# A change to a kernel

A Trainium2 kernel in raw Bass. Each change is traced through the code before it is run; then its result is given, and at the end why.

## The inputs

From the reference program:

~~~python
D_MODEL = 1024
BATCH = 1
SEQ = 256
DEPTH = 2
N_MIXERS = 2
Q_BLOCK = 128
ROPE_THETA = 10000.0
NORM_EPS = 1e-6
DIFF_HEAD_DIM = 64
DIFF_HEADS = D_MODEL // (2 * DIFF_HEAD_DIM)
DIFF_QK_WIDTH = DIFF_HEADS * 2 * DIFF_HEAD_DIM
DIFF_V_DIM = 2 * DIFF_HEAD_DIM
DIFF_V_WIDTH = DIFF_HEADS * DIFF_V_DIM
MLA_NOPE = 128
MLA_ROPE = 64
MLA_QK_DIM = MLA_NOPE + MLA_ROPE
MLA_V = 128
MLA_HEADS = D_MODEL // MLA_V
MLA_Q_LORA = 3 * D_MODEL // 8
MLA_KV_LORA = D_MODEL // 4
MLA_A_WIDTH = MLA_Q_LORA + MLA_KV_LORA + MLA_ROPE
N_GROUPS = 8
EXPERTS_PER_GROUP = 8
N_EXPERTS = N_GROUPS * EXPERTS_PER_GROUP
TOP_K = 2
EXPERT_FF = D_MODEL // 4
DEPTH_2 = 1
HEAD_DIM = 64
N_HEADS_SWA = D_MODEL // (2 * HEAD_DIM)
N_KV_SWA = max(1, N_HEADS_SWA // 4)
N_HEADS_FOX = D_MODEL // (2 * HEAD_DIM)
WINDOW = 128
BLOCK = 128
D_FF = ((8 * D_MODEL // 3 + 127) // 128) * 128
CONV_WIDTH = 3
EPS = 1e-6
NEG = -1e30
Q_A = N_HEADS_SWA * HEAD_DIM
KV_A = N_KV_SWA * HEAD_DIM
F_B = N_HEADS_FOX
def setup_inputs(seed=0):
    out = dict(first_inputs(seed))
    for name, value in second_inputs(seed + 1).items():
        if name != "x":
            out[name + "_2"] = value
    return out
def setup_inputs(seed=0):
    import zlib
    import numpy as np
    out = dict(_drawn_inputs(seed))
    spreads = {}
    factors = {'diff_lambda_k2': 4.106,
     'mla_q_a_norm': 5.603,
     'mla_kv_a_norm': 2.992,
     'mla_q_norm': 7.694,
     'mla_k_norm': 5.313,
     'moe_b_group': 3.882,
     'moe_b_expert': 3.93,
     'b_ada_2': 3.371,
     'g_attn_2': 7.717,
     'b_f_2': 3.42,
     'sinks_2': 170.309,
     'g_mlp_2': 4.803,
     'conv_b_2': 8.0}
    for name, (base, spread) in spreads.items():
        noise = np.random.default_rng([zlib.crc32(name.encode()), seed]).standard_normal(out[name].shape)
        drawn = base * np.exp(spread * noise) if base else spread * noise
        out[name] = __import__('jax').numpy.asarray(drawn.astype(out[name].dtype))
    for name, factor in factors.items():
        out[name] = (out[name] * factor).astype(out[name].dtype)
    return out
~~~

## The kernel

This version passes the check below. Parts that the changes do not touch are left out, as marked.

~~~python
import math
from contextlib import ExitStack
import numpy as np
import concourse.bass as bass
from concourse import mybir
ALU = mybir.AluOpType
ACT = mybir.ActivationFunctionType
F32 = mybir.dt.float32
I32 = mybir.dt.int32
AX = mybir.AxisListType.X
P = 128
S = 256
TT = S // P
D = 1024
DC = D // P
# ... lines 16 to 18 left out
NB = 512
RING = 12
UNIT = 2048
# ... lines 22 to 36 left out
HEADS = 8
ROT = 64
MLA_Q, MLA_KV, MLA_QK, NOPE = 384, 256, 192, 128
# ... lines 40 to 44 left out
class Kind:
    def __init__(self, experts, cap):
        self.experts, self.cap, self.step = experts, cap, experts * (cap + 1)
# ... lines 48 to 73 left out
    diagonal, earlier = np.where(k <= q, q - k, FAR), np.where(q + P - k < WINDOW, q + P - k, FAR)
    dist = np.concatenate([diagonal, earlier, diagonal], 1)
    before = (np.arange(P)[:, None] < np.arange(P)[None, :]).astype(np.float32)
# ... lines 77 to 81 left out
def build(nc, t, out):
    with ExitStack() as ctx:
        def sb(name, shape, dt=F32):
            return ctx.enter_context(nc.sbuf_tensor(name, shape, dt))
        class Signal:
            def __init__(self, handle, base=0):
                self.sem, self.base = handle, base
# ... lines 89 to 93 left out
        def shared(kind, total):
            if kind not in counted_up:
                counted_up[kind] = [ctx.enter_context(nc.semaphore(kind)), 0]
            signal = Signal(*counted_up[kind])
            counted_up[kind][1] += total
            return signal
# ... lines 100 to 103 left out
        A = sb("A", [P, 8192])
# ... lines 105 to 113 left out
        ident, ones, before = at["ident"], at["ones"], at["before"]
# ... lines 115 to 139 left out
        modrow = sb("modrow", [P, NB])
# ... lines 141 to 143 left out
        bank = [ctx.enter_context(nc.psum_tensor(f"bank{i}", [P, NB], F32)) for i in range(8)]
# ... lines 145 to 147 left out
        unit_done = sem("unit_done")
        dve_step, pool_step = sem("dve_step"), sem("pool_step")
        class Steps:
            def __init__(self, signal):
                self.count_sem, self.n, self.eng = signal, 0, None
# ... lines 153 to 164 left out
        def plan(view, src):
            cursor[0] += 1
            return take((cursor[0] - 1) % RING, view, src)
        def plan_experts():
            base = len(units)
            from_ring = [(cursor[0] + k) % RING for k in range(RING)]
            first = [RING + 2, RING + 3, RING, RING + 1] + from_ring[0:11] + [RING + 4, RING + 5, RING + 6, from_ring[11]]
# ... lines 172 to 176 left out
        def slot(u):
            s = units[u][2]
            if s < RING:
                return ring[:, s, :]
            s -= RING
            return BC[:, s * UNIT:(s + 1) * UNIT] if s < IN_BC else A[:, (s - IN_BC) * UNIT:(s - IN_BC + 1) * UNIT]
        def load_unit(sp, u):
            view, src, s, nth, earlier = units[u]
            if earlier is not None:
                sp.wait_ge(*unit_done(earlier + 1))
            sp.dma_start(view(slot(u)), src).then_inc(unit_full[s].sem, 16)
# ... lines 188 to 191 left out
        def norm_stage(tile_ready, gain, shift=None, extra=(), late_root=False):
            st = Stage()
# ... lines 194 to 276 left out
        def keep_warm(pe, b, width, times=1):
            for _ in range(times):
                nc.tensor.matmul(bank[b][:, 0:width], ident, konst[:, P:P + width], start=True, stop=True)
        class OutStage:
            def __init__(self, blocks, add_to, heads_norm=None, gain=None):
                self.blocks, self.add_to, self.heads_norm, self.gain = blocks, add_to, heads_norm, gain
                self.summed, self.added = shared("block_summed", 2), shared("block_added", 2 * TT)
                self.turned = shared("turn_done", 4)
                self.out_v, self.out_a = shared("turn_out_v", TT), shared("turn_out_a", TT)
# ... lines 286 to 320 left out
            def product(self, pe, n):
                for u, view, cn, _ in self.blocks[n][1]:
# ... lines 323 to 328 left out
                    i.then_inc(unit_done.sem, 1)
            def add(self, dve, tt, n):
                if tt == 0:
                    dve.wait_ge(*self.summed(n + 1))
                else:
                    dve.wait_ge(*unit_done(self.blocks[n][1][-1][0] + 1))
                self.add_to(tt, n, bank[2 * (1 - tt) + n][:, :]).then_inc(self.added.sem, 1)
            def ready(self, eng, tt):
                eng.wait_ge(*self.added(2 * (tt + 1)))
            def tensor(self, pe, i, heads_ready):
                if self.heads_norm:
                    if i == HEADS - 1:
                        self.turn_heads(pe, 0, 0, heads_ready)
                    if i == HEADS + 2:
                        self.turn_heads(pe, 0, 1, heads_ready)
                    counts = (2, 2, 0, 2, 2, 2, 1, 1)
                else:
                    if i == HEADS:
                        self.turn_heads(pe, 0, 0, heads_ready)
                        self.turn_heads(pe, 0, 1, heads_ready)
                    counts = (0, 2, 2, 2, 2, 2, 2, 2)
                if i >= HEADS:
                    self.pieces(pe, sum(counts[:i - HEADS]), sum(counts[:i - HEADS + 1]))
                if i == 2 * HEADS - 1:
                    self.turn_heads(pe, 1, 0, heads_ready)
                    self.left = sum(counts)
# ... lines 355 to 357 left out
            def scalar(self, act, i):
                if i == (HEADS - 1 if self.heads_norm else HEADS):
                    self.evac_heads(act, 0, 0)
                if i == 2 * HEADS - 1:
                    self.evac_heads(act, 1, 0)
# ... lines 363 to 376 left out
        def project_stage(name, ready, lhs, blocks, evac, fold=None, sbanks=(0, 1, 2, 3), turn_next=None, parted=None):
            st = Stage()
            copied = shared("product_copied", TT * len(blocks))
# ... lines 380 to 383 left out
            def tensor(pe):
                for n, (w, parts) in enumerate(blocks):
                    if n >= 2:
                        pe.wait_ge(*copied(2 * (n - 1)))
                    total = sum(p[2] for p in parts)
                    for tiles in ([(0,), (1,)] if n == 0 else [(0, 1)]):
                        if n == 0:
                            ready(pe, tiles[0])
                        seen = 0
                        for u, view, cn, keep in parts:
                            split = parted if parted and n == 0 and tiles[0] == 0 and seen == 0 else None
                            if split:
                                pe.wait_ge(*split(16))
                            else:
                                unit_here(pe, u)
                            for tt in tiles:
                                for c in range(cn):
                                    if split and c == cn // 2:
                                        unit_here(pe, u)
                                    if turn_next and n == 0 and tt == 0 and seen + c == total - 2:
                                        turn_next(pe)
                                    i = nc.tensor.matmul(ps(n, tt)[:, 0:w], lhs(seen + c, tt), view(slot(u))[:, c, :],
                                                         start=(seen + c == 0), stop=(seen + c == total - 1))
                            seen += cn
                            if tiles[-1] == 1:
                                i.then_inc((unit_done if not keep else kept[0]).sem, 1)
# ... lines 410 to 416 left out
            def block_ready(eng, n):
                if n in kept_of:
                    eng.wait_ge(*kept[0](kept_of[n]))
                else:
                    eng.wait_ge(*unit_done(last_unit(n) + 1))
            def drain(eng):
                for n, (w, parts) in enumerate(blocks):
                    block_ready(eng, n)
                    for tt in range(TT):
                        evac(eng, n, tt, ps(n, tt)[:, 0:w]).then_inc(copied.sem, 1)
                    if fold:
                        fold(eng, n)
            st.tensor, st.drain, st.copied = tensor, drain, copied
            return st
        def square_units(w, ncols, order="(p c)", kc=DC, per=4, col0=0, nb=NB):
            src = w.rearrange("(p c) n -> p c n", c=kc) if order == "(p c)" else w.rearrange("(c p) n -> p c n", p=P)
            blocks = []
            for n0 in range(0, ncols, nb):
                wd = min(nb, ncols - n0)
                parts = []
                for c0 in range(0, kc, per):
                    cn = min(per, kc - c0)
                    def view(a, wd=wd, cn=cn):
                        return a[:, 0:cn * wd].rearrange("p (c n) -> p c n", c=cn)
                    u = plan(view, src[:, c0:c0 + cn, col0 + n0:col0 + n0 + wd])
                    parts.append((u, view, cn, False))
                blocks.append((wd, parts))
            return blocks
        def turn_stage(name, ready, jobs, scalar_only=False, fill_ready=None, banks=(4, 5),
                       beside=None):
            st = Stage()
            fills = [jobs[i:i + 2] for i in range(0, len(jobs), 2)]
            by_scalar = [scalar_only or f % 2 == 1 for f in range(len(fills))]
            turned, out_v, out_a = (shared("turn_done", len(fills)), shared("turn_out_v", by_scalar.count(False)),
                                    shared("turn_out_a", by_scalar.count(True)))
            def left(eng, f):
                (eng.wait_ge(*(out_a if by_scalar[f] else out_v)(by_scalar[0:f + 1].count(by_scalar[f]))))
            def tensor(pe):
                ready(pe)
                for f, fill in enumerate(fills):
                    if beside:
                        beside(pe, f)
                    if f >= len(banks):
                        left(pe, f - len(banks))
                    if fill_ready:
                        fill_ready(pe, f)
                    for k, (src, w, dst, scale) in enumerate(fill):
                        for tt in range(TT):
                            i = nc.tensor.transpose(bank[banks[f % len(banks)]][0:w, k * S + tt * P:k * S + (tt + 1) * P],
                                                    src(tt), ident)
                    i.then_inc(turned.sem, 1)
            def evac(eng, scalar):
                for f, fill in enumerate(fills):
# ... lines 470 to 472 left out
                    for k, (src, w, dst, scale) in enumerate(fill):
                        ps = bank[banks[f % len(banks)]][0:w, k * S:(k + 1) * S]
                        if scalar and scale is not None:
                            i = nc.scalar.activation(dst, ps, ACT.Identity, scale=scale)
                        elif scalar:
                            i = nc.scalar.activation(dst, ps, ACT.Copy)
                        elif scale is not None:
                            i = nc.vector.tensor_scalar(dst, ps, scale, None, ALU.mult)
                        else:
                            i = nc.vector.tensor_copy(dst, ps)
                    i.then_inc((out_a if scalar else out_v).sem, 1)
            def vector(dve):
                evac(dve, False)
            def scalar(act):
                evac(act, True)
# ... lines 488 to 494 stand in the diff
                            turned_in=pT, heads_ready=None, beside=None):
            st = Stage()
            items = TT * HEADS
            maps = len(heads[0][0])
            outs = 1 if mix else maps
            scored, masked, maxed = (shared("head_scored", maps * items), shared("head_masked", maps * items),
                                     shared("head_maxed", TT * sink))
            exped, mixed, turned = (shared("head_exped", items), shared("head_mixed", items if mix else 0),
                                    shared("head_turned", items))
            copied, summed, stored = (shared("head_copied", items), shared("head_summed", items),
                                      shared("head_stored", items))
# ... lines 506 to 513 left out
            def tensor(pe):
                ready(pe)
                def score(i):
# ... lines 517 to 519 left out
                    if beside:
                        beside.keys_ready(pe, i)
                    for m in range(maps):
                        pairs = heads[h][0][m]
# ... lines 524 to 527 left out
                def turn(i):
                    tt, h, w = place(i)
                    pe.wait_ge(*(mixed if mix else exped)(i + 1))
                    if i >= 1:
                        pe.wait_ge(*copied(i))
                    for m in range(outs):
                        for j in range(tt + 1):
                            x = nc.tensor.transpose(turn_bank[:, m * w + j * P:m * w + (j + 1) * P],
                                                    SC[:, i % 3, m, j * P:(j + 1) * P], ident)
                    x.then_inc(turned.sem, 1)
                def sum_v(i):
                    tt, h, w = place(i)
                    pe.wait_ge(*copied(i + 1))
                    if i >= 1:
                        pe.wait_ge(*stored(i))
                    dv_w = P // outs
                    for m in range(outs):
                        for j in range(tt + 1):
                            x = nc.tensor.matmul(out_bank[:, m * dv_w:(m + 1) * dv_w],
                                                 turned_p[:, i % 3, m * w + j * P:m * w + (j + 1) * P], heads[h][1](j, m),
# ... lines 548 to 550 left out
                    score(i)
                if filler:
                    filler.tensor(pe, 0)
                if beside:
                    beside.tensor(pe, 0)
                for i in range(items):
                    turn(i)
                    if i + ahead < items:
# ... lines 559 to 565 stand in the diff
                    out.tensor(pe, i, heads_out)
                    sum_v(i)
                out.tensor_end(pe, heads_out)
            def heads_out(eng, tt, g):
                if heads_ready:
                    heads_ready(eng, tt, g)
                else:
                    eng.wait_ge(*stored(HEADS * tt + 4 * g + 4))
            def vector(dve):
# ... lines 575 to 590 left out
                def weigh(i):
# ... lines 592 to 595 left out
                    if i >= 3:
                        dve.wait_ge(*stored(i - 2))
                    dv.done(nc.vector.reciprocal(rden[:, i % 3, 0:maps], den[:, i % 3, 0:maps]))
                    if mix:
# ... lines 600 to 605 left out
                def store(i):
# ... lines 607 to 615 left out
                    x.then_inc(stored.sem, 1)
# ... lines 617 to 631 left out
            def scalar(act):
                def exps(i):
                    tt, h, w = place(i)
                    if h < sink:
                        act.wait_ge(*maxed(sink * tt + h + 1))
                    for m in range(maps):
                        if h >= sink:
                            act.wait_ge(*masked(maps * i + m + 1))
                        x = nc.scalar.activation(SC[:, i % 3, m, 0:w], SC[:, i % 3, m, 0:w], ACT.Exp, scale=-1.0,
                                                 bias=nmax[:, i % 3, m:m + 1], accum_out=den[:, i % 3, m:m + 1])
                    if h < sink:
                        x = nc.scalar.activation(dsink[:, i % 3, :], dsink[:, i % 3, :], ACT.Exp)
                    x.then_inc(exped.sem, 1)
                def copy(i):
                    tt, h, w = place(i)
                    act.wait_ge(*turned(i + 1))
                    if i >= 3:
                        act.wait_ge(*summed(i - 2))
                    nc.scalar.activation(turned_p[:, i % 3, 0:outs * w], turn_bank[:, 0:outs * w],
                                         ACT.Copy).then_inc(copied.sem, 1)
                exps(0)
                exps(1)
                for i in range(items):
                    copy(i)
                    if i + 2 < items:
                        exps(i + 2)
                    if filler and i < HEADS:
                        filler.scalar(act, i)
                    if beside:
                        beside.scalar(act, i)
                    if squares and i >= 1:
                        act.wait_ge(*stored(i))
                        squares(act, i - 1)
                    out.scalar(act, i)
                if squares:
                    act.wait_ge(*stored(items))
                    squares(act, items - 1)
            def done(eng):
                eng.wait_ge(*stored(items))
# ... lines 671 to 712 left out
        first = sem("first")
# ... lines 714 to 723 left out
        n1 = norm_stage(lambda eng, tt: eng.wait_ge(*x_in[tt](16 * (2 - tt))), gains[:, 0, 0, :], extra=[(first, N_FIRST)],
# ... lines 725 to 762 left out
        p1_sq, p1_ss, p1_rs = shared("head_sq", 8), shared("head_ss", 8), shared("head_rs", 8)
        sq1 = hn[:, 0, :].rearrange("p (b n) -> p b n", b=2)
        rot1 = hn[:, 1, :].rearrange("p (b n) -> p b n", b=2)
        def square_qk(act, n):
            if n >= 4:
                return
            for tt in range(TT):
                j = 2 * n + tt
                act.wait_ge(*p1.copied(j + 1))
                if j >= 2:
                    act.wait_ge(*p1_ss(j - 1))
                nc.scalar.activation(sq1[:, j % 2, :], qk_rows[:, tt, n * NB:(n + 1) * NB], ACT.Square).then_inc(p1_sq.sem, 1)
# ... lines 775 to 785 left out
        def rope_vector(dve):
            for n in range(4):
                for tt in range(TT):
                    j = 2 * n + tt
                    x = qk_rows[:, tt, n * NB:(n + 1) * NB].rearrange("p (g d) -> p g d", d=ROT)
# ... lines 791 to 805 left out
                po.done(nc.gpsimd.tensor_scalar(stat[:, 96:104], stat[:, a:a + 8], 1.0 / ROT, EPS, ALU.mult, ALU.add))
                nc.gpsimd.tensor_tensor(stat[:, b:b + 8], stat[:, 96:104], half[:, 0:8], ALU.pow).then_inc(p1_rs.sem, 1)
        qkT = BC[:, 0:8192].rearrange("p (j s) -> p j s", s=S)
        jobs = []
        for h in range(HEADS):
            for qk in range(2):
                jobs.append((lambda tt, c0=qk * D + h * P: qk_rows[:, tt, c0:c0 + P], P, qkT[:, 2 * h + qk, :], None))
        def t1_ready(pe):
# ... lines 814 to 831 stand in the diff
                        pe.wait_ge(*self.copied(g - self.g0))
# ... lines 833 to 839 stand in the diff
                    if c < DC - 1:
                        continue
                    j = g - self.g0
                    act.wait_ge(*unit_done(u + 1))
                    if g > 0:
                        act.wait_ge(*self.stored(16 * j))
                    nc.scalar.activation(modrow[:, :], self.bank[:, :], ACT.Copy).then_inc(self.copied.sem, 1)
                    act.wait_ge(*self.copied(j + 1))
                    act.dma_start(mod_dram[g * UNIT:(g + 1) * UNIT].rearrange("(q n) -> q n", q=4),
                                  modrow[0:P:32, :]).then_inc(self.stored.sem, 16)
            def bank_read(self, eng):
# ... lines 851 to 863 stand in the diff
                a, b = m * ROT, (m + 1) * ROT
                return [(lambda tt: qkT[a:b, 2 * h, tt * P:(tt + 1) * P], lambda k0, k1: qkT[a:b, 2 * h + 1, k0:k1])]
            return [part(0), part(1)], lambda kt, m: v_rows[:, kt, h * P:(h + 1) * P]
        n_sq, n_rs, n_out = shared("sum_sq", TT * HEADS), shared("sum_rs", TT * HEADS), shared("sum_out", 4)
        sub_sq = BC[:, 9728:9728 + 2 * P].rearrange("p (t d) -> p t d", t=2)
        def a1_ready(pe):
            t1.ready(pe)
            pe.wait_ge(*set_up(1))
            pe.wait_ge(*p1.copied(12))
        def causal_bias(i, m, dve):
# ... lines 874 to 880 left out
        def sub_norm(dve, tt, g):
            first = HEADS * tt + 4 * g
            dve.wait_ge(*n_rs(first + 4))
            o = hn[:, tt, 4 * g * P:(4 * g + 4) * P].rearrange("p (h d) -> p h d", d=P)
            nc.vector.tensor_tensor(o, o, stat[:, 80 + first:84 + first].unsqueeze(2).broadcast_to([P, 4, P]),
# ... lines 886 to 892 left out
        def add_x(tt, n, ps):
            xs = X[:, tt, n * NB:(n + 1) * NB]
# ... lines 895 to 897 left out
        o1 = OutStage(square_units(t["diff_w_out"][0], D, order="(c p)"), add_x, sub_norm, subln)
        a1 = attention_stage("a1", a1_ready, [diff_head(h) for h in range(HEADS)], ROT ** -0.5, causal_bias, o1,
                             filler=cond1, mix=True, squares=sub_squares,
                             heads_ready=lambda eng, tt, g: eng.wait_ge(*n_out(2 * tt + g + 1)))
        def moe(layer, name, x_ready, x_free, rows_free, slots_free, filler, after_norm=None):
            st = Stage()
            nrm = norm_stage(x_ready, gains[:, 1, layer, :], late_root=True)
            st.norm = nrm
            gain = gains[:, 1, layer, :]
            table_in, logits, gexp, gexp_in = (shared("table_in", 48), shared("logits", 1), shared("gexp", 2),
                                               shared("gexp_in", 1))
            picked, counted, ranked = shared("picked", 1), shared("counted", 2), shared("ranked", 1)
            rank_spread, ordered = shared("rank_spread", 1), shared("ordered", 1)
            diagonal, replicated, overflow = shared("diagonal", 1), shared("replicated", 1), shared("overflow", 1)
            one_hot, gathered = shared("one_hot", BLOCKS), shared("gathered", 2 * BLOCKS)
            tokens_v, tokens_a = shared("tokens_v", BLOCKS), shared("tokens_a", BLOCKS)
            exped, hid_ready, h_turned = (shared("gate_exped", BLOCKS), shared("hid_ready", BLOCKS),
# ... lines 915 to 990 left out
            def tensor(pe):
# ... lines 992 to 1060 left out
                def block(b, m, kind, following, i=None):
                    n, u0 = kind.experts, base + m
                    def here(u):
                        s, nth = units[u][2:4]
                        pe.wait_ge(*unit_full[s](16 * nth if i is None else i * (16 * LOOPED) + 16 * nth))
# ... lines 1066 to 1068 left out
                    for part in range(2):
                        for q in range(n):
                            here(u0 + part * n + q)
                        next(g).then_inc(unit_done.sem, n)
# ... lines 1073 to 1094 left out
                    next(g).then_inc(unit_done.sem, n)
# ... lines 1096 to 1151 left out
            def vector(dve):
# ... lines 1153 to 1266 left out
                def block(b, m, kind, following, i=None):
# ... lines 1268 to 1272 left out
                    if following is not None:
# ... lines 1274 to 1277 left out
                        make_hot(pair_iota if following is PAIR else quad_iota, col_now, P, wait).then_inc(one_hot.sem, 1)
# ... lines 1279 to 1290 left out
                    else:
                        wait(nc.vector.tensor_scalar(row_now, pair_row if kind is PAIR else quad_row, float(first_col(b)),
# ... lines 1293 to 1297 left out
                    nc.vector.tensor_copy(yrow[:, 0:NB], SIDE[0][:, :]).then_inc(rows_v.sem, 1)
# ... lines 1299 to 1303 left out
                with dve.If(over > 0):
# ... lines 1305 to 1324 left out
                    with dve.Fori(0, E) as e:
                        with dve.Fori(0, WINDOWS) as k:
# ... lines 1327 to 1343 left out
                            nc.vector.tensor_copy(f_rows_at[:, NB:D], SIDE[1][0:CAP, :]).then_inc(f_rows.sem, 1)
            def scalar(act):
                for tt in range(TT):
                    act.wait_ge(*nrm.rooted(tt + 1))
                    nc.scalar.activation(tokens_by_channel[:, tt, :, :], X[:, tt, :].rearrange("p (j c) -> p c j", c=DC),
                                         ACT.Copy, scale=nrm.rstd[:, tt:tt + 1]).then_inc(hn_ready.sem, 1)
                act.wait_ge(*gexp_in(1))
                nc.scalar.activation(g_dist, g_dist, ACT.Exp).then_inc(gexp.sem, 1)
                nc.scalar.activation(e_dist, e_dist, ACT.Exp).then_inc(gexp.sem, 1)
                nc.scalar.activation(stat[:, 9:10], half[:, 0:1], ACT.Copy).then_inc(f_down.sem, 1)
                def tokens(b):
                    act.wait_ge(*gathered(2 * b + 2))
                    for c in range(4, DC):
                        i = nc.scalar.activation(xg[:, c, :], TOKENS[1][:, (c - 4) * P:(c - 3) * P], ACT.Identity,
                                                 scale=gain[:, c:c + 1])
                    i.then_inc(tokens_a.sem, 1)
                def copy_hidden(rows):
                    return nc.scalar.activation(hidT[:, :, 0:rows],
                                                HID[:, 0:2 * P].rearrange("p (c n) -> p c n", c=2)[:, :, 0:rows], ACT.Copy)
                def block(b, m, kind, following, i=None):
                    act.wait_ge(*after_gates(m, kind))
                    nc.scalar.activation(eb[:, 0, :], GATE[:, 0:FF], ACT.Exp, scale=-1.0).then_inc(exped.sem, 1)
                    if i is None and b == 0:
                        filler.scalar(act, 7)
                    act.wait_ge(*h_turned(b + 1))
                    copy_hidden(P).then_inc(hT_ready.sem, 1)
                    if following is not None:
                        tokens(b + 1)
                    act.wait_ge(*after_down(m, kind))
                    nc.scalar.activation(yrow[:, NB:D], SIDE[1][:, :], ACT.Copy).then_inc(rows_a.sem, 1)
                tokens(0)
                first_blocks(block)
                with act.Fori(0, QUADS - 1) as i:
                    block(i + 3, i * 12 + 24, QUAD, QUAD, i)
                block(BLOCKS - 1, 3 * E - 12, QUAD, None)
                act.wait_ge(*overflow(1))
                over = act.value_load(over_i[0:1, 0:1], min_val=0, max_val=S)
                with act.If(over > 0):
                    with act.Fori(0, E * WINDOWS) as n:
                        act.wait_ge(*f_up(n + 1))
                        nc.scalar.activation(eb[0:CAP, 0, :], GATE[0:CAP, 0:FF], ACT.Exp, scale=-1.0).then_inc(f_exp.sem, 1)
                        act.wait_ge(*f_turned(n + 1))
                        copy_hidden(CAP).then_inc(f_hT.sem, 1)
            def sync(sp):
                def load(m, w, expert, i=None):
                    u = base + m
                    s, earlier = units[u][2], units[u][4]
                    if earlier is not None:
                        sp.wait_ge(*unit_done(earlier + 1 if i is None else i * (12 * PER) + (earlier + 1)))
                    expert_src = w[bass.ds(expert, 1), :, :].rearrange("e (p c) n -> p (e c n)", p=P)
                    sp.dma_start(slot(u), expert_src).then_inc(unit_full[s].sem, 16)
# ... lines 1395 to 1460 left out
        n2 = norm_stage(m1.ready, gains[:, 0, 1, :], late_root=True)
        A_WIDTH = MLA_Q + MLA_KV + ROT
        def copy_a(eng, n, tt, ps):
            n2.have_root(eng)
            return nc.scalar.activation(hn[:, tt, n * NB:n * NB + ps.shape[1]], ps, ACT.Copy, scale=n2.rstd[:, tt:tt + 1])
        pe_zeroed = sem("pe_zeroed")
        a_sq, a_rs = shared("sum_sq", 4), shared("sum_rs", 2)
        a_parts = [(0, MLA_Q), (MLA_Q, MLA_Q + MLA_KV)]
        def latent_scalar(act, k):
            a, b = a_parts[k]
            act.wait_ge(*pa.copied(2 * k + 2))
# ... lines 1472 to 1474 left out
        pa = project_stage("pa", n2.tile, hT_lhs, square_units(t["mla_w_a"][0], A_WIDTH), copy_a, latent_scalar,
# ... lines 1476 to 1484 left out
        t3 = turn_stage("t3", lambda pe: pe.wait_ge(*pa.copied(2)),
# ... lines 1486 to 1488 left out
                        fill_ready=lambda pe, f: pe.wait_ge(*pa.copied(2 if f == 0 else 4)))
        q_l = A[:, 0:3072].rearrange("p (t h d) -> p t h d", t=TT, h=HEADS)
        k_l = A[:, 3072:6144].rearrange("p (t h d) -> p t h d", t=TT, h=HEADS)
        v_l = A[:, 6144:8192].rearrange("p (t h d) -> p t h d", t=TT, h=HEADS)
        def copy_q(eng, n, tt, ps):
            eng.wait_ge(*a_rs(1))
            return nc.scalar.activation(q_l[:, tt, 2 * n:2 * n + 2, :], ps.rearrange("p (h d) -> p h d", h=2), ACT.Copy,
                                        scale=stat[:, 448 + tt:449 + tt])
        def copy_kv(eng, n, tt, ps):
# ... lines 1498 to 1500 left out
            nc.scalar.activation(k_l[:, tt, 2 * n:2 * n + 2, 0:NOPE], kv[:, :, 0:NOPE], ACT.Copy, scale=r)
            return nc.scalar.activation(v_l[:, tt, 2 * n:2 * n + 2, :], kv[:, :, NOPE:], ACT.Copy, scale=r)
        pq = project_stage("pq", lambda pe, tt: t3.ready(pe), lambda c, tt: cT[:, c, tt * P:(tt + 1) * P],
                           square_units(t["mla_w_qb"][0], 1536, kc=3, per=3, nb=2 * MLA_QK), copy_q,
                           lambda act, n: heads_scalar(act, (2 * n, 2 * n + 1)))
        kv_src = t["mla_w_kvb"][0].rearrange("(p c) n -> p c n", c=2)
        kv_blocks = []
        for n in range(2):
            u = plan(lambda a: a.rearrange("p (c n) -> p c n", c=2), kv_src[:, :, n * 1024:(n + 1) * 1024])
            for hf in range(2):
                kv_blocks.append((NB, [(u, lambda a, hf=hf: a.rearrange("p (c n) -> p c n", c=2)[:, :, hf * NB:(hf + 1) * NB],
# ... lines 1512 to 1517 stand in the diff
                   for n in range(4) for tt in range(TT)]
        L_HEADS = 2
        l_spare = (hn[:, :, :].rearrange("p t d -> p (t d)"), hT[:, :, :].rearrange("p c s -> p (c s)"))
        def l_squares(j):
            return l_spare[j % 2][:, 0:L_HEADS * MLA_QK].rearrange("p (h d) -> p h d", h=L_HEADS)
        def heads_scalar(act, items):
            for j in items:
                x, qk, tt = l_items[j]
                act.wait_ge(*l_pe(2))
                act.wait_ge(*(pkv if qk else pq).copied(j % 8 // 2 * 2 + 2))
# ... lines 1528 to 1530 left out
        pkv = project_stage("pkv", q_left, lambda c, tt: cT[:, 3 + c, tt * P:(tt + 1) * P], kv_blocks, copy_kv,
                            lambda act, n: heads_scalar(act, (8 + 2 * n, 9 + 2 * n)))
        def heads_gpsimd(pool):
            for j in range(len(l_items)):
# ... lines 1535 to 1537 left out
                po.done(nc.gpsimd.tensor_scalar(mean, stat[:, a:a + n], 1.0 / MLA_QK, EPS, ALU.mult, ALU.add))
                nc.gpsimd.tensor_tensor(stat[:, b:b + n], mean, half[:, 0:n], ALU.pow).then_inc(l_rs.sem, 1)
        def heads_vector(dve):
            for tt in range(TT):
                nc.vector.tensor_copy(k_l[:, tt, :, NOPE:], hn[:, tt, MLA_Q + MLA_KV:A_WIDTH].unsqueeze(1)
# ... lines 1543 to 1564 left out
        peT = BC[:, 16 * S:32 * S].rearrange("p (h k s) -> p h k s", h=HEADS, k=2)
        def l_turn(name, x, k, **how):
            jobs = []
            for h in range(HEADS):
                jobs.append((lambda tt, h=h: x[:, tt, h, 0:NOPE], P, nopeT[:, h, k, :], mla_gain[:, 5 + k:6 + k]))
                jobs.append((lambda tt, h=h: x[:, tt, h, NOPE:], ROT, peT[0:ROT, h, k, :], None))
            return turn_stage(name, lambda pe: pe.wait_ge(*l_qk(8 * k + 8)), jobs, **how)
        def condition(pe, first, last):
# ... lines 1573 to 1588 stand in the diff
            nc.gpsimd.memset(BC[ROT:P, 16 * S:32 * S], 0.0).then_inc(pe_zeroed.sem, 1)
        def l_turned(pe):
            pe.wait_ge(*pe_zeroed(1))
            t4q.ready(pe)
            t4k.ready(pe)
        def latent_head(h):
# ... lines 1595 to 1620 stand in the diff
        MOD = (0, 1, 3, 4)
        def conditioning_gpsimd(pool):
            cond3.ready(pool)
            for k, m in enumerate(MOD):
                pool.dma_start(modc[:, k, :], mod_dram[m * D:(m + 1) * D].rearrange("(p c) -> p c", c=DC)
                               ).then_inc(mod_in.sem, 16)
                pool.dma_start(b_cols[:, k, :], t["b_ada_2"][m * D:(m + 1) * D].rearrange("(p c) -> p c", c=DC)
                               ).then_inc(mod_in.sem, 16)
# ... lines 1629 to 1636 left out
        n3 = norm_stage(m2.ready, modc[:, 1, :], shift=modc[:, 0, :], extra=[(mod_ready, 1)])
# ... lines 1638 to 1642 left out
        def z_unit(col):
            return plan(wide_unit, in_src[:, :, col:col + 2 * P])
        z_blocks = square_units(t["w_in_2"], 264, col0=VB + 2 * P)
        z_blocks.append((2 * P, [(z_unit(VB), wide_unit, DC, False)]))
        kv_unit = z_unit(KA)
        z_blocks.append((P, [(kv_unit, lambda a: wide_unit(a)[:, :, P:], DC, True)]))
        z_at = (VB + 2 * P, VB, VA)
        def copy_z(eng, n, tt, ps):
            return nc.scalar.activation(z[:, tt, z_at[n]:z_at[n] + ps.shape[1]], ps, ACT.Copy)
# ... lines 1652 to 1660 left out
        def channel_block(pe, f, b):
            u = turned_units[f]
            unit_here(pe, u)
            w = wide_unit(slot(u))
# ... lines 1665 to 1667 left out
            if f == 0 or b == 1:
                i.then_inc(unit_done.sem, 1)
        def channels_tensor(pe):
            for f in range(5):
                if f < 4:
                    pe.wait_ge(*pz.copied(4 if f < 2 else 6))
# ... lines 1674 to 1680 left out
            def tensor(self, pe, i):
                if i < 4:
                    f = 5 + i // 2
                    if i % 2 == 0:
                        z_left(pe, f - 4 if f == 5 else 4)
                    channel_block(pe, f, i % 2)
                elif i < HEADS:
                    keep_warm(pe, 3, 2 * P)
            def scalar(self, act, i):
                if i == 0:
                    channels_evac(act, 5)
# ... lines 1692 to 1700 left out
        def channels_evac(eng, f):
            eng.wait_ge(*unit_done(turned_units[f] + 1))
# ... lines 1703 to 1729 left out
        def forget_vector(dve):
            dve.wait_ge(*pz.copied(2))
# ... lines 1732 to 1776 left out
        def z_ready(pe):
            pe.wait_ge(*pz.copied(6))
# ... lines 1779 to 1781 left out
        SWA_PAIRS = HEADS // 2
        def head_pair(h):
            k0 = h // 2 if h < SWA_PAIRS else 2 + h - SWA_PAIRS
# ... lines 1785 to 1822 left out
        def gate_gpsimd(pool, k):
            m = (2, 5)[k]
            pool.dma_start(gate_rows[k], mod_dram[m * D:(m + 1) * D].partition_broadcast(P)).then_inc(gate_in[k].sem, 16)
            pool.dma_start(gate_bias[k], t["b_ada_2"][m * D:(m + 1) * D].partition_broadcast(P)).then_inc(gate_in[k].sem, 16)
# ... lines 1827 to 1868 left out
        def mlp_tensor(pe):
# ... lines 1870 to 1889 left out
            for n in range(2 * PAIRS):
# ... lines 1891 to 1896 left out
                i.then_inc(unit_done.sem, 1)
# ... lines 1898 to 1912 left out
        def mlp_scalar(act):
            for j in range(PAIRS):
                for h in range(2):
                    n = 2 * j + h
                    act.wait_ge(*unit_done(up_units[j][h] + 1))
                    if j >= 2:
                        act.wait_ge(*raw_used(n - 3))
                    nc.scalar.activation(raw[:, j % 2, h, :], bank[n % 4][:, :], ACT.Copy).then_inc(raw_copied.sem, 1)
# ... lines 1921 to 1959 left out
        last_sq, last_rs, result = shared("sum_sq", 2), shared("sum_rs", 2), sem("result")
# ... lines 1961 to 2014 left out
        def _(act):
            act.dma_start(ident, t["constants"][:, 0:P]).then_inc(x_in[0].sem, 16)
# ... lines 2017 to 2029 left out
            pkv.drain(act)
# ... lines 2031 to 2045 left out
        def _(dve):
            dv.eng = dve
            nc.vector.memset(pT[:, 0:NB], 0.0).then_inc(cleared.sem, 1)
# ... lines 2049 to 2060 left out
            t4k.vector(dve)
            a2.vector(dve)
            close_vector_late(dve, o2, m2.norm)
# ... lines 2064 to 2072 left out
        def _(pe):
            pe.wait_ge(*cleared(1))
            def multiply_cleared():
                nc.tensor.matmul(bank[3][:, :], pT[:, 0:P], pT[:, 0:NB], start=True, stop=True)
# ... lines 2077 to 2081 left out
            t1.tensor(pe)
            a1.tensor(pe)
            close_tensor(pe, o1, m1.norm)
            m1.tensor(pe)
            close_tensor_short(pe, m1, n2)
            pa.tensor(pe)
            t3.tensor(pe)
            pq.tensor(pe)
# ... lines 2090 to 2096 stand in the diff
            close_tensor_short(pe, m2, n3)
            pz.tensor(pe)
            channels_tensor(pe)
            a3.tensor(pe)
            close_tensor(pe, o3, n4)
            mlp_tensor(pe)
INPUTS = ["x", "attn_norm", "ffn_norm", "diff_w_in", "diff_q_norm", "diff_k_norm", "diff_lambda_q1",
          "diff_lambda_k1", "diff_lambda_q2", "diff_lambda_k2", "diff_subln", "diff_w_out", "mla_w_a",
          "mla_q_a_norm", "mla_kv_a_norm", "mla_w_qb", "mla_w_kvb", "mla_q_norm", "mla_k_norm", "mla_w_out",
# ... lines 2106 to 2108 left out
def kernel(**inputs):
# ... lines 2110 to 2120 left out
    out = nc.dram_tensor("out_0", (1, S, D), F32, kind="ExternalOutput").ap()
# ... lines 2122 to 2124 left out
~~~

## The check

Each version is built for the chip and then run in the instruction-level simulator with its race detector on. The run must end, and the outputs must be finite and agree with the reference within bounds. A version can fail by a data race, a semaphore race, a deadlock, NaN or inf, wrong values, a read of memory that it has not written, or a refusal by the build. The simulator fills memory that was never written with NaN and refuses most reads of bytes that still belong to an earlier tile. The race detector takes semaphore waits and drains, with what follows from them, as order. Queue order serves between TensorE's matmuls and transposes, except in the row-tile case below; on another engine it does not order a compute instruction's write after an earlier compute instruction's read, whatever the distance. It also counts as data races, when nothing orders them, two engines on one PSUM bank and 32-partition quadrant, reads included; two matmuls from different row tiles of one tiling mode into one bank and quadrant; and two Pool instructions in which different Q7 cores both read or both write the same 16 partitions, the cores being counted from each operand's start partition. A wait on an engine's compute instruction covers its earlier compute instructions. Most reads of SBUF or PSUM bytes last written under another tensor's name are refused, padding included.

## Change 1, to the kernel above

~~~diff
--- before.py
+++ after.py
@@ -488,7 +488,7 @@
             def done(eng):
                 eng.wait_ge(*out_v(by_scalar.count(False)))
                 eng.wait_ge(*out_a(by_scalar.count(True)))
-            st.tensor, st.vector, st.scalar, st.ready = tensor, vector, scalar, done
+            st.tensor, st.vector, st.scalar, st.ready, st.left = tensor, vector, scalar, done, left
             return st
         SC = BC[:, 8192:8192 + 6 * S].rearrange("p (b m s) -> p b m s", b=3, m=2)
         def attention_stage(name, ready, heads, scale, bias, out, filler=None, mix=False, sink=0, squares=None,
@@ -559,7 +559,7 @@
                         score(i + ahead)
                     if filler and i + 1 < HEADS:
                         filler.tensor(pe, i + 1)
-                    if filler and i == (HEADS + 2 if mix else HEADS):
+                    if filler and i == HEADS + 2:
                         filler.bank_read(pe)
                     if beside:
                         beside.tensor(pe, i + 1)
@@ -814,18 +814,30 @@
             pe.wait_ge(*p1_qk(1))
         t1 = turn_stage("t1", t1_ready, jobs)
         class Conditioning:
-            def __init__(self, g0, g1, heads, at_bank):
-                self.bank = bank[at_bank]
+            def __init__(self, g0, g1, heads, at_bank, first=DC):
+                self.bank = self.early_bank = bank[at_bank]
                 w = t["w_ada_2"].rearrange("(p c) n -> p c n", c=DC)
                 total = g1 - g0
                 self.jobs = [[] for _ in range(heads)]
                 self.copied = shared("mod_copied", total)
+                self.carried, self.first = shared("mod_carried", int(first < DC)), first
                 self.stored = shared("mod_stored", 16 * total)
                 self.total, self.g0 = total, g0
-                for k in range(total * DC):
-                    g, c = g0 + k // DC, k % DC
-                    u = plan(lambda a: a, w[:, c, g * UNIT:(g + 1) * UNIT])
-                    self.jobs[k * heads // (total * DC)].append((g, c, u))
+                def plan_units(k0, k1):
+                    for k in range(k0, k1):
+                        g, c = g0 + k // DC, k % DC
+                        u = plan(lambda a: a, w[:, c, g * UNIT:(g + 1) * UNIT])
+                        self.jobs[k * heads // (total * DC)].append((g, c, u))
+                plan_units(0, total * DC if first == DC else first)
+                self.plan_rest = lambda: plan_units(first, DC)
+            def carry_over(self, pe, to_bank):
+                pe.wait_ge(*self.carried(1))
+                self.bank = to_bank
+                nc.tensor.matmul(to_bank[:, :], ident, modrow[:, :], start=True, stop=False)
+            def carry(self, act):
+                act.wait_ge(*unit_done(self.jobs[self.first - 1][-1][2] + 1))
+                act.wait_ge(*self.stored(0))
+                nc.scalar.activation(modrow[:, :], self.early_bank[:, :], ACT.Copy).then_inc(self.carried.sem, 1)
             def tensor(self, pe, h):
                 for g, c, u in self.jobs[h]:
                     if c == 0 and g > self.g0:
@@ -833,7 +845,7 @@
                     unit_here(pe, u)
                     for q in range(4):
                         i = nc.tensor.matmul(self.bank[32 * q:32 * q + 32, :], cond_c[:, c:c + 1].broadcast_to([P, 32]),
-                                             slot(u)[:, q * NB:(q + 1) * NB], start=(c == 0), stop=(c == DC - 1))
+                                             slot(u)[:, q * NB:(q + 1) * NB], start=(c == 0), stop=(c in (self.first - 1, DC - 1)))
                     i.then_inc(unit_done.sem, 1)
             def scalar(self, act, h):
                 for g, c, u in self.jobs[h]:
@@ -851,13 +863,6 @@
                 eng.wait_ge(*self.copied(self.total))
             def ready(self, eng):
                 eng.wait_ge(*self.stored(16 * self.total))
-        class KeepWarm:
-            def tensor(self, pe, h):
-                keep_warm(pe, 1, NB)
-            def bank_read(self, pe):
-                pass
-            def scalar(self, act, h):
-                pass
         cond1 = Conditioning(0, 1, HEADS, 3)
         def diff_head(h):
             def part(m):
@@ -1512,6 +1517,15 @@
                                         2, hf == 0)]))
         def q_left(pe, tt):
             pe.wait_ge(*pq.copied(8))
+        cond3 = Conditioning(2, 3, 8, 7, first=5)
+        class Carried:
+            def tensor(self, pe, i):
+                pass
+            def bank_read(self, pe):
+                pe.wait_ge(*cond3.carried(1))
+            def scalar(self, act, i):
+                if i == 3:
+                    cond3.carry(act)
         l_sq, l_ss, l_rs = shared("head_sq", 16), shared("head_ss", 16), shared("head_rs", 16)
         l_pe, l_qk = sem("l_pe"), sem("l_qk")
         l_items = [(x[:, tt, 2 * n:2 * n + 2, :], qk, tt) for qk, x in enumerate((q_l, k_l))
@@ -1573,16 +1587,15 @@
             for h in range(first, last):
                 cond3.tensor(pe, h)
         def beside_queries(pe, f):
-            if f == 2:
-                pe.wait_ge(*pkv.copied(8))
-                condition(pe, 0, 4)
+            if f == 3:
+                condition(pe, 0, 3)
+            if f == 6:
+                condition(pe, 3, 4)
         def beside_keys(pe, f):
-            if f == 0:
-                condition(pe, 4, 6)
-            if f == 2:
-                t4q.ready(pe)
-        t4q = l_turn("t4q", q_l, 0, scalar_only=True, beside=beside_queries)
-        t4k = l_turn("t4k", k_l, 1, banks=(6, 7, 4, 5), beside=beside_keys)
+            if f < 3:
+                t4q.left(pe, 5 + f)
+        t4q = l_turn("t4q", q_l, 0, scalar_only=True, banks=(4, 5, 6), beside=beside_queries)
+        t4k = l_turn("t4k", k_l, 1, banks=(6, 4, 5), beside=beside_keys)
         def rotary_zero_gpsimd(pool):
             m1.ready(pool, 1)
             pool.wait_ge(*n2.rooted(TT))
@@ -1595,26 +1608,30 @@
             pairs = [(lambda tt, x=x: x[:, h, 0, tt * P:(tt + 1) * P], lambda k0, k1, x=x: x[:, h, 1, k0:k1])
                      for x in (nopeT, peT)]
             return [pairs], lambda kt, m: v_l[:, kt, h, :]
-        cond3 = Conditioning(2, 3, 8, 3)
-        class Stored:
-            def tensor(self, pe, i):
-                pass
+        o2 = OutStage(square_units(t["mla_w_out"][0], D, order="(c p)"), add_x)
+        a2 = attention_stage("a2", l_turned, [latent_head(h) for h in range(HEADS)], MLA_QK ** -0.5, causal_bias, o2,
+                             filler=Carried())
+        cond3.plan_rest()
+        class InHead:
+            def tensor(self, pe, k):
+                if k == 0:
+                    cond3.carry_over(pe, bank[1])
+                elif k in (1, 4, 6):
+                    cond3.tensor(pe, {1: 5, 4: 6, 6: 7}[k])
+                else:
+                    keep_warm(pe, 0, NB)
             def bank_read(self, pe):
                 cond3.bank_read(pe)
-            def scalar(self, act, i):
-                if i == 2:
-                    cond3.scalar(act, 7)
-        o2 = OutStage(square_units(t["mla_w_out"][0], D, order="(c p)"), add_x)
-        a2 = attention_stage("a2", l_turned, [latent_head(h) for h in range(HEADS)], MLA_QK ** -0.5, causal_bias, o2,
-                             filler=Stored())
+            def scalar(self, act, k):
+                cond3.scalar(act, 7)
         m2_base = len(units)
         def rows_turned(eng):
             t4q.ready(eng)
             t4k.ready(eng)
         first_half_2, second_half_2 = scored_by(a2, 1, HEADS + 3), scored_by(a2, 1, 2 * HEADS - 1)
         m2 = moe(1, "m2", o2.ready, a2.ready, rows_turned,
-                 [(m, rows_turned) for m in range(4, 12)] +
-                 [(0, first_half_2), (2, first_half_2), (1, second_half_2), (3, second_half_2)], KeepWarm(), lambda pool: conditioning_gpsimd(pool))
+                 [(m, rows_turned) for m in range(4, 9)] +
+                 [(0, first_half_2), (2, first_half_2), (1, second_half_2), (3, second_half_2)], InHead(), lambda pool: conditioning_gpsimd(pool))
         m2_units = (m2_base, m2_base + 3 * E)
         mod_in, mod_ready = sem("mod_in"), sem("mod_ready")
         b_cols = stat[:, 256:288].rearrange("p (k c) -> p k c", k=4)
@@ -2090,7 +2107,7 @@
             pkv.tensor(pe)
             t4q.tensor(pe)
             t4k.tensor(pe)
-            condition(pe, 6, 8)
+            condition(pe, 4, 5)
             a2.tensor(pe)
             close_tensor(pe, o2, m2.norm)
             m2.tensor(pe)
~~~

### Trace

1. Hunks in order.
 - `turn_stage` exports `left`.
 - `bank_read` moves to `i == HEADS + 2` for every filler.
 - `Conditioning` gains `first`, `early_bank`, `mod_carried`, split planning, `carry_over` and `carry`; `stop` also falls on `c == first - 1`.
 - `KeepWarm` goes.
 - `cond3` is built earlier, in bank 7, with `first=5`; `Carried` is new.
 - `t4q` uses banks (4, 5, 6) and `t4k` uses (6, 4, 5); the conditioning calls move and the `pkv.copied(8)` wait goes.
 - After `o2` and `a2`, `plan_rest` and `InHead` (banks 1 and 0) follow; the `slots_free` range becomes 4..8.
 - PE runs `condition(pe, 4, 5)` before a2.

2. Unit order. `unit_done` is one counter, so consumption must match planning. With total 1 and heads 8, `k * heads // (total * DC)` equals k. Jobs 0..4 are planned after `kv_blocks`, jobs 5..7 by `plan_rest` after o2's units, and then come m2's units. PE consumes 0, 1, 2 at t4q f=3, 3 at f=6, 4 after t4k, then o2's units, then 5, 6, 7 at InHead k=1, 4, 6. The orders agree, provided that the unprinted `moe` tensor calls k=0..7 before its first expert unit.

3. Turn banks. Each of t4q and t4k has 16 jobs, so 8 fills. In t4q, fill 3 reuses bank 4 after `left(0)`, and fill 7 uses bank 5 after `left(4)`. The last users are fill 5 on bank 6, fill 6 on bank 4 and fill 7 on bank 5. In t4k, f=0, 1, 2 go to banks 6, 4, 5 after `t4q.left(5)`, `left(6)`, `left(7)`, that is `out_a` at 6, 7, 8. The mapping is exact. From f=3 the stage's own `left(f - 3)` serves, with alternating engines counted by `by_scalar`.

4. Does the lost `pkv.copied(8)` wait expose anything? It guarded bank 3, which pkv uses through the default `sbanks`. The new accumulation is in bank 7, outside 0..3. Banks 0..3 are next used after `t4k.ready`, and t4k starts after `l_qk(16)`. The key items behind that run in `heads_scalar` after `pkv.copied` up to 8 (j=15 gives 7//2*2+2 = 8). The middle lines of that chain are left out.

5. Accumulation in bank 7. c=0 starts in each of the four column strips, c=1..4 add, and c=4 stops. The Trainium skill gives `last_mm` no effect on hardware, and no later product of `cond3` adds to bank 7, so the extra stop does no harm; for `first=DC` the tuple is (7, 7), as before. Act's `carry` waits for job 4's unit plus one, and that increment sits on the last matmul, so all five contributions are complete.

6. The modrow buffer. `stored(0)` on the shared signal is the base left by the earlier conditionings, so the previous store DMA from modrow is complete before `carry` overwrites it. PE then waits for `carried(1)` and multiplies `ident` by modrow with `start=True` over all of bank 1. c=5, 6, 7 have `start=False` and add. The has_written bits were set by the full-width matmul, so nothing is overwritten. Later act rewrites modrow after job 7's `unit_done`, which follows the carry matmul on PE. No printed line uses modrow in between, though its other users may be hidden.

7. Bank 7 inside a2. The score, turn and output bank choices are left out, so whether a2 writes bank 7 before i=3 is not decided. After i=3 the order is good: turn(8) waits for `copied(8)`, which is act's copy(7), behind `carry` on the same engine, so even a head turn at i=8, ahead of `bank_read` at 10, comes after the bank 7 read. Bank 3 no longer holds conditioning, so the later `bank_read` opens nothing there.

8. Which bank does the final evacuation read? `scalar` uses `self.bank[:, :]`, and `carry_over` sets `self.bank = to_bank` while PE's program is being traced. The file has `def _(act)` above `def _(pe)`. If bodies are traced in that order, act would copy bank 7 rather than bank 1, giving wrong modulation or a bank race. If PE is traced first, act reads bank 1. `carry` names `early_bank` explicitly, which is needed only in the second case. The registration lines and the builder's order are not printed, so this remains the main risk and not a finding.

9. m2 head. Bank 1 carried `KeepWarm` through the same head before, so carry at k=0 writes a bank PE already wrote there. `keep_warm` now writes bank 0 at k=0's siblings 2, 3, 5, 7; o2's reads of banks 0 and 1 are both tt=1 adds, and other bank 0 users in the head are not shown. `InHead.bank_read` waits for `copied(1)`, which act raises in block 0 after the gate exponent.

10. Could Pool hang? `conditioning_gpsimd` waits for `cond3.ready`, now met only after act's block 0. If m2's Pool program had routing work after that callback, a cycle would form. Its placement is left out, so no cycle is shown.

11. Slots. The last 12 ring units are now 5 conditioning, 4 of o2 and 3 rest, so m=4..8 take the five conditioning slots, matching `range(4, 9)`. m=8 reuses job 4's slot, consumed after t4k and so not covered by `rows_turned`. The ring's `earlier` wait in `load` is the printed guard for that slot; the code filling `earlier` is left out. m=13, 14 and the last ring slot follow the rest units, consumed in the head before the expert units.

12. Weighing. No printed line proves a fault. The riskiest access is the final read of `self.bank`, followed by the Pool wait. The explicit `early_bank` and the exact t4q/t4k slot pairing fit a design whose PE body is traced before act's. The forecast is a pass, held with moderate confidence; the alternative is wrong values or a bank race from reading bank 7.

Verdict before the run: it passes the check (chance of passing: 58 in 100).

### Result

The version failed with a data race.

~~~text
PsumBankConflict: PSUM bank conflict (core 0): Activation READ(bank7) and the earlier DVE READ(bank7) both use PSUM bank 7, partitions 0-31, and nothing orders them: the earlier instruction is DVE instruction #849 and engine Activation is only synchronized with DVE instructions through #829.
Prior Instruction I-4584 : DVE TensorTensor out=[dt.float32@A_set+5120:[[8192, 1], [1, 64]]] in=[dt.float32@bank7_set:[[512, 1], [1, 64]], dt.float32@A_set+4992:[[8192, 1], [1, 64]]] op=AluOpType.subtract  update:S[dve_step]++1
Current Instruction I-2914 : ACT Activation wait:S[mod_stored]>=32 out=[dt.float32@modrow_set:[[512, 128], [1, 512]]] in=[dt.float32@bank7_set:[[512, 128], [1, 512]], 0, 1, 0] func=ActivationFunctionType.Copy  update:S[mod_copied]++1
~~~

## Trying a fix

Step 8 found it. Activation I-2914, with `mod_stored`>=32 and `mod_copied`, is that evacuation, traced with `self.bank` still bank 7; DVE I-4584 (#849) reads bank 7 unordered. The repair tried here fixes bank 1 as the final bank before any engine body is traced.

~~~diff
--- before.py
+++ after.py
@@ -816,5 +816,5 @@
         class Conditioning:
             def __init__(self, g0, g1, heads, at_bank, first=DC):
-                self.bank = self.early_bank = bank[at_bank]
+                self.bank = self.early_bank = self.late_bank = bank[at_bank]
                 w = t["w_ada_2"].rearrange("(p c) n -> p c n", c=DC)
                 total = g1 - g0
@@ -831,8 +831,8 @@
                 plan_units(0, total * DC if first == DC else first)
                 self.plan_rest = lambda: plan_units(first, DC)
-            def carry_over(self, pe, to_bank):
+            def carry_over(self, pe):
                 pe.wait_ge(*self.carried(1))
-                self.bank = to_bank
-                nc.tensor.matmul(to_bank[:, :], ident, modrow[:, :], start=True, stop=False)
+                self.bank = self.late_bank
+                nc.tensor.matmul(self.bank[:, :], ident, modrow[:, :], start=True, stop=False)
             def carry(self, act):
                 act.wait_ge(*unit_done(self.jobs[self.first - 1][-1][2] + 1))
@@ -856,5 +856,5 @@
                     if g > 0:
                         act.wait_ge(*self.stored(16 * j))
-                    nc.scalar.activation(modrow[:, :], self.bank[:, :], ACT.Copy).then_inc(self.copied.sem, 1)
+                    nc.scalar.activation(modrow[:, :], self.late_bank[:, :], ACT.Copy).then_inc(self.copied.sem, 1)
                     act.wait_ge(*self.copied(j + 1))
                     act.dma_start(mod_dram[g * UNIT:(g + 1) * UNIT].rearrange("(q n) -> q n", q=4),
@@ -1519,4 +1519,5 @@
             pe.wait_ge(*pq.copied(8))
         cond3 = Conditioning(2, 3, 8, 7, first=5)
+        cond3.late_bank = bank[1]
         class Carried:
             def tensor(self, pe, i):
@@ -1616,5 +1617,5 @@
             def tensor(self, pe, k):
                 if k == 0:
-                    cond3.carry_over(pe, bank[1])
+                    cond3.carry_over(pe)
                 elif k in (1, 4, 6):
                     cond3.tensor(pe, {1: 5, 4: 6, 6: 7}[k])
~~~

The final copy now reads bank 1, where the carried sum and the last three products lie, whatever order the bodies are traced in. Undivided conditionings keep `at_bank`, and no count changes. What remains open is the left-out part of `moe`: where `bank_read` stands before the next write of bank 1, whether bank 0 is free for `keep_warm`, and where Pool waits. The old filler wrote bank 1 in the same head, which favours a pass. Chance of passing: 80 in 100.

The patched version passed the check.

The run confirms that reading bank 1 through `late_bank` removes the conflict and that the outputs agree; the patched version was not run on a chip. It cures the fault, adds no wait, and keeps the split accumulation, `Carried` and `InHead`. No printed line calls for another mend. Passing shows no fault in `moe`'s left-out lines, about which the forecast guessed. The new `carry_over` signature was not tested apart from the `scalar` line.

## Why change 1 failed

The only switch to the later bank was the Python assignment `self.bank = to_bank` in `carry_over`, executed while PE's body is traced, and `def _(act)` stands above `def _(pe)`. The deciding rule comes from the check: two engines on one PSUM bank and quadrant, reads included, need order. Before the change `cond3` used bank 3 throughout, with no reassignment, so trace order could not matter.

A chip would be harmed: the stored modulation would come from the wrong bank on any schedule (not run). The Trainium skill's PSUM page also measures concurrent ScalarE and VectorE reads of one bank and quadrant as `PSUM_COLLISION`.

The trace in hindsight. Step 8 reached the cause but left it open as the builder's order. Step 12 then took `early_bank` and the t4q/t4k slot pairing as evidence that PE's body is traced before act's. That was assumed: `carry` reads bank 7 by that name under either order, so the name is at most a hint, and the slot pairing says nothing about it. The printed order `def _(act)`, `def _(dve)`, `def _(pe)` is the order in which Python reaches the bodies, and nothing printed gives a reason to reverse it. That order should have decided the forecast.

Step 7 followed bank 7 only through a2, and step 9 weighed only banks 0 and 1 in m2's head; no step asked which engine uses bank 7 there.

The Pool hang weighed in step 10 is not a fault: the patched version keeps those lines and ends. The slot and counter arithmetic of steps 2, 3 and 11 recounts correctly.

To carry over. When a change reassigns a Python attribute inside one engine's traced body and another engine's body reads it, check which body is traced first; the reader gets the value at its own trace time, whatever semaphores order the instructions.
